# A change to a kernel

A Trainium2 kernel in Tile. Each change is traced through the code before it is run; then its result is given, and at the end why.

## The inputs

From the reference program:

~~~python
D_MODEL = 1024
BATCH = 1
SEQ = 512
DEPTH = 2
N_A = DEPTH // 2
N_B = DEPTH - N_A
CONV_WIDTH = 31
N_HEADS = 8
HEAD_DIM = 64
V_DIM = 2 * HEAD_DIM
QK_WIDTH = 2 * N_HEADS * HEAD_DIM
V_WIDTH = N_HEADS * V_DIM
N_BUCKETS = 32
MAX_DISTANCE = 128
Q_BLOCK = 128
N_EXPERTS = 16
N_GROUPS = 4
EXPERTS_PER_GROUP = N_EXPERTS // N_GROUPS
TOP_K = 2
D_EXPERT = 512
ALPHA = (2.0 * DEPTH) ** 0.25
BETA = (8.0 * DEPTH) ** -0.25
LN_EPS = 1e-5
kernel_name = "yoco_conformer_diffattn_grouped_moe"
_drawn_inputs = setup_inputs
def setup_inputs(seed: int = 0) -> dict:
    key = jax.random.key(seed)
    ks = jax.random.split(key, 32)
    nrm = jax.random.normal
    D, f32 = D_MODEL, jnp.float32
    w_kv_k = nrm(ks[9], (D, QK_WIDTH), f32) * D ** -0.5
    w_kv_v = nrm(ks[10], (D, V_WIDTH), f32) * D ** -0.5 * BETA
    return {
        "x": nrm(ks[0], (BATCH, SEQ, D), f32),
        "a_w_pw1": nrm(ks[1], (N_A, D, 2 * D), f32) * D ** -0.5,
        "a_b_pw1": 0.02 * nrm(ks[2], (N_A, 2 * D), f32),
        "a_w_dw": nrm(ks[3], (N_A, CONV_WIDTH, D), f32) * CONV_WIDTH ** -0.5,
        "a_b_dw": 0.02 * nrm(ks[4], (N_A, D), f32),
        "a_ln_g": 1.0 + 0.02 * nrm(ks[5], (N_A, D), f32),
        "a_ln_b": 0.02 * nrm(ks[6], (N_A, D), f32),
        "a_w_pw2": nrm(ks[7], (N_A, D, D), f32) * D ** -0.5 * BETA,
        "a_b_pw2": 0.02 * nrm(ks[8], (N_A, D), f32),
        "w_kv": jnp.concatenate([w_kv_k, w_kv_v], axis=1),
        "b_w_q": nrm(ks[11], (N_B, D, QK_WIDTH), f32) * D ** -0.5,
        "b_lambda": 0.1 * nrm(ks[12], (N_B, 4, HEAD_DIM), f32),
        "b_subln_g": 1.0 + 0.02 * nrm(ks[13], (N_B, V_DIM), f32),
        "b_w_o": nrm(ks[14], (N_B, V_WIDTH, D), f32) * V_WIDTH ** -0.5 * BETA,
        "rel_bias": 0.5 * nrm(ks[15], (N_BUCKETS, N_HEADS), f32),
        "ln_mix_g": 1.0 + 0.02 * nrm(ks[16], (DEPTH, D), f32),
        "ln_mix_b": 0.02 * nrm(ks[17], (DEPTH, D), f32),
        "ln_ffn_g": 1.0 + 0.02 * nrm(ks[18], (DEPTH, D), f32),
        "ln_ffn_b": 0.02 * nrm(ks[19], (DEPTH, D), f32),
        "router_w": nrm(ks[20], (D, N_EXPERTS), f32) * D ** -0.5,
        "router_bias": 0.01 * nrm(ks[21], (N_EXPERTS,), f32),
        "moe_w_gate": nrm(ks[22], (DEPTH, N_EXPERTS, D, D_EXPERT), f32) * D ** -0.5,
        "moe_w_up": nrm(ks[23], (DEPTH, N_EXPERTS, D, D_EXPERT), f32) * D ** -0.5,
        "moe_w_down": nrm(ks[24], (DEPTH, N_EXPERTS, D_EXPERT, D), f32) * D_EXPERT ** -0.5 * BETA,
    }
def setup_inputs(seed=0):
    import zlib
    import numpy as np
    out = dict(_drawn_inputs(seed))
    spreads = {}
    factors = {'a_b_pw1': 3.638, 'b_subln_g': 4.482}
    for name, (base, spread) in spreads.items():
        noise = np.random.default_rng([zlib.crc32(name.encode()), seed]).standard_normal(out[name].shape)
        drawn = base * np.exp(spread * noise) if base else spread * noise
        out[name] = __import__('jax').numpy.asarray(drawn.astype(out[name].dtype))
    for name, factor in factors.items():
        out[name] = (out[name] * factor).astype(out[name].dtype)
    return out
~~~

## The kernel

This version passes the check below. Parts that the changes do not touch are left out, as marked.

~~~python
import itertools
import math
from contextlib import ExitStack
import numpy as np
import concourse.bass as bass
import concourse.tile as tile
from concourse import mybir
from concourse._compat import with_exitstack
F32 = mybir.dt.float32
F32R = mybir.dt.float32r
F16 = mybir.dt.float16
I32 = mybir.dt.int32
AF = mybir.ActivationFunctionType
ALU = mybir.AluOpType
ET = mybir.EngineType
AX = mybir.AxisListType
PSUM = bass.MemoryType.PSUM
DRAM = bass.MemoryType.DRAM
P = 128
D = 1024
T = 512
NT = T // P
KC = D // P
TAPS = 31
HEADS = 8
E = 16
NG = 4
F = 512
EPS = 1e-5
ALPHA = 4.0 ** 0.25
# ... lines 31 to 36 stand in the diff
XL_LOW = "VVVVVVVV"
SEGS = {0: "G31", 1: "V31", 2: "V31", 3: "G31", 4: "V31", 5: "V31", 6: "P20 V11", 7: "P16 G6 V9"}
SEG_ORDER = (0, 1, 2, 3, 4, 5, 6, 7)
CV_BANKS = (4, 5, 6)
PE_BANKS = (0, 1, 2, 3)
STAT_BANKS = (2, 3, 7)
W1_LOW = "VVVVVVVVVVVVVVVV"
HL_LOW = "V"
W2_SLOT = (2, 3, 0, 1)
W2_LOW = "VVVVGGGG"
LN_LOW = "GGGGGGGG"
PRI = dict(x=0, w1=1, diag=1, prod=2, add=3, turn=3, w2=4, bp2=5, gw=5, conv=5, tiny=1, hh=1)
LN_PARTS = ((0, 1, 2), (3, 4), (5, 6), (7,))
C_ID, C_TRI, C_IOTA, C_TID, C_TIE, C_EXP, C_T16 = 0, 128, 256, 384, 388, 404, 420
C_W = 676
L_REL = 384
def shape_constants():
    c = np.zeros((P, C_W), np.float32)
    p = np.arange(P)
    c[:, C_ID:C_ID + P] = np.eye(P)
    c[:, C_TRI:C_TRI + P] = (p[:, None] < p[None, :])
    c[:, C_IOTA:C_IOTA + P] = p[None, :] + 1
    c[:, C_TID:C_TID + NT] = p[:, None] + P * np.arange(NT)[None, :]
    q = np.arange(4)
    c[:, C_TIE:C_TIE + 16] = np.where(q[None, :] < q[:, None], -2.0 ** -126, 0.0).reshape(1, -1)
    c[:, C_EXP:C_EXP + E] = np.arange(E)[None, :]
    e = np.arange(E)
    c[:, C_T16:C_T16 + E * E] = (e[None, :] < e[:, None]).astype(np.float32).reshape(1, -1)
    rel = 255 - np.arange(L_REL)
    n = np.maximum(rel, 0)
    nf = np.maximum(n, 1).astype(np.float32)
    large = 16 + (np.log(nf / 16) / math.log(8.0) * 16).astype(np.int32)
    bucket = np.where(n < 16, n, np.minimum(large, 31))
    oh = np.zeros((33, L_REL), np.float32)
    for i in range(L_REL):
        if rel[i] >= 0:
            oh[bucket[i], i] += 1
            oh[31, i] -= 1
        else:
            oh[32, i] = -BIG
    return c, oh
class Plan:
    BETWEEN, DMA = .2, 2.0
    def __init__(self):
        self.todo, self.writer, self.readers = [], {}, {}
    def add(self, eng, cost, fn, reads=(), writes=(), prio=0):
        i = len(self.todo)
        after = set()
        for k in reads:
            after.add(self.writer.get(k))
            self.readers.setdefault(k, set()).add(i)
        for k in writes:
            after.add(self.writer.get(k))
            after |= self.readers.pop(k, set())
            self.writer[k] = i
        after -= {None, i}
        self.todo.append((eng, cost, fn, after, (prio, i)))
    def run(self):
        n = len(self.todo)
        users = [[] for _ in range(n)]
        missing = [len(t[3]) for t in self.todo]
        for i, t in enumerate(self.todo):
            for j in t[3]:
                users[j].append(i)
# ... lines 101 to 103 left out
        while ready:
# ... lines 105 to 108 left out
            self.log.append((at, cost, eng, prio))
            if eng != "NONE":
                free[eng] = at + cost
            for j in users[i]:
# ... lines 113 to 116 left out
                if not missing[j]:
                    ready.append(j)
# ... lines 119 to 121 left out
        self.buf, self.at = buf, 0
    def tile(self, shape):
        n = math.prod(shape[1:])
        v = self.buf[0:shape[0], self.at:self.at + n]
        self.at += n
        return v.rearrange("p (a b) -> p a b", b=shape[2]) if len(shape) == 3 else v
@with_exitstack
def trunk(ctx: ExitStack, tc, x, a_w_pw1, a_b_pw1, a_w_dw, a_b_dw, a_ln_g, a_ln_b, a_w_pw2, a_b_pw2,
# ... lines 130 to 135 left out
    def nm(s):
        uid[0] += 1
        return f"{s}_{uid[0]}"
    cp = ctx.enter_context(tc.tile_pool(name="cp", bufs=1))
    ring = ctx.enter_context(tc.tile_pool(name="ring", bufs=4))
# ... lines 141 to 148 left out
    dr = ctx.enter_context(tc.tile_pool(name="dr", bufs=1, space=DRAM))
# ... lines 150 to 156 left out
    psum_plan(all=8)
    nxt = {}
    home = (ring, "raw", RAW)
    ways = [[home]]
    def load(src, shape):
        way = ways[-1]
        way.append(way.pop(0))
# ... lines 164 to 179 left out
    def piece(src, shape):
        return parts(load(src, shape))
# ... lines 182 to 187 left out
    def mm3(acc, sh, sl, mh, ml, first, last):
        PE.matmul(acc, sh, mh, start=first, stop=False)
        PE.matmul(acc, sh, ml, start=False, stop=False)
        return PE.matmul(acc, sl, mh, start=False, stop=last).ins
    xs = [dr.tile([T, D], F32, name=f"xs{i}") for i in range(2)]
    x1 = dr.tile([T, D], F32, name="x1")
    ys = [dr.tile([T, D], F32, name=f"ys{i}") for i in range(2)]
# ... lines 195 to 215 left out
    def rstd_of(dst, var, n, scale=None, eps=EPS):
        t = cp.tile([P, 8], F32, tag="rs_t", name=nm("rs_t"), bufs=4)
        if scale is None:
# ... lines 219 to 247 left out
    def store_rows(l, tsl, r):
        S.dma_start(xs[l][tsl], r)
        S.dma_start(ys[l][tsl], r)
# ... lines 251 to 273 left out
        nxt["aff"] = A.activation(aff, lg, AF.Sigmoid, scale=-1.0).ins
        sel = t4("sel", [P, NT, E])
        V.tensor_tensor(sel, aff, rb[:, None, :].to_broadcast([P, NT, E]), op=ALU.add)
        def ranks(name, key, n):
            full = [P, n, 4, 4]
            before = scratch[:, 0:n]
            V.tensor_tensor(before, key[:, :, None, :].to_broadcast(full), key[:, :, :, None].to_broadcast(full),
                            op=ALU.subtract)
            V.tensor_tensor(before, before, tie4[:, None].to_broadcast(full), op=ALU.is_gt)
            rank = t4(name, [P, n, 4])
            V.tensor_reduce(rank, before, axis=AX.X, op=ALU.add)
            return rank
        s4 = sel.rearrange("p t (g e) -> p (t g) e", g=NG)
        rank = ranks("rank", s4, NT * NG)
        o1 = t4("o1", [P, NT, E])
        V.scalar_tensor_tensor(o1.rearrange("p t (g e) -> p (t g) e", g=NG), rank, 2.0, s4, op0=ALU.is_lt, op1=ALU.mult)
        m1 = t4("gm1", [P, NT, 1])
        gs = t4("gs", [P, NT, NG])
        V.tensor_reduce(gs, o1.rearrange("p t (g e) -> p t g e", g=NG), axis=AX.X, op=ALU.add)
        gr = ranks("grank", gs, NT)
        V.tensor_scalar(gr, gr, 0.0, None, op0=ALU.is_equal)
        msk = t4("msk", [P, NT, E], F16)
        V.scalar_tensor_tensor(msk.rearrange("p t (g e) -> p (t g) e", g=NG), rank, 2.0,
                               gr.rearrange("p t g -> p (t g)")[:, :, None].to_broadcast([P, NT * NG, 4]),
                               op0=ALU.is_lt, op1=ALU.mult)
        pc = bank([P, NT + 1, E])
        PE.matmul(pc[:, 0:NT], tri16, msk, start=True, stop=False)
        for b in range(NT - 1):
            PE.matmul(pc[:, b + 1:NT], ones16, msk[:, b:b + 1].to_broadcast([P, NT - 1 - b, E]),
                      start=False, stop=(b == NT - 2))
        pos = t4("pos", [P, NT, E])
        V.scalar_tensor_tensor(pos, pc[:, 0:NT], 1.0, msk, op0=ALU.add, op1=ALU.mult)
        for b in range(NT):
            PE.matmul(pc[:, NT], ones16, msk[:, b], start=(b == 0), stop=(b == NT - 1))
        return dict(pos=pos, msk=msk, aff=aff, pc=pc, m1=m1, gt=o1)
    def route_gates(R):
        g, m1 = R["gt"], R["m1"]
        V.tensor_tensor(g, R["aff"], R["msk"], op=ALU.mult)
        V.tensor_reduce(m1, g, axis=AX.X, op=ALU.add)
        V.reciprocal(m1, m1)
        V.tensor_scalar(m1, m1, 1.0 / ALPHA, None, op0=ALU.mult)
        V.tensor_tensor(g, g, m1.to_broadcast([P, NT, E]), op=ALU.mult)
        gp = t4("gp", [P, NT, E, 3], F16)
        V.tensor_copy(gp[:, :, :, 0], g)
        for k in (1, 2):
            V.tensor_tensor(g, g, gp[:, :, :, k - 1], op=ALU.subtract)
            V.tensor_scalar(g, g, 4096.0, None, op0=ALU.mult)
            V.tensor_copy(gp[:, :, :, k], g)
        R["gp"] = gp
        cnt = t4("cnt", [P, E])
        V.tensor_copy(cnt, R["pc"][:, NT])
        nb = t4("nb", [P, E])
        nb2 = t4("nb2", [P, E])
        V.tensor_scalar(nb, cnt, float(P), None, op0=ALU.is_gt)
        for k in (2, 3):
            V.tensor_scalar(nb2, cnt, float(k * P), None, op0=ALU.is_gt)
            V.tensor_tensor(nb, nb, nb2, op=ALU.add)
        nx = t4("nx", [P, 1])
        V.tensor_reduce(nx, nb, axis=AX.X, op=ALU.add)
        nxi = t4("nxi", [P, 1], I32)
        V.tensor_copy(nxi, nx)
# ... lines 335 to 341 stand in the diff
            st.callback(ways.pop)
            xg_bufs = []
            def onehot(pcol):
                oh = mp.tile([P, NT, P], F16, tag="oh", name=nm("oh"), bufs=3)
# ... lines 346 to 360 stand in the diff
                V.tensor_tensor(sg[:, :n], t[:, :n], gps[:, :, 0], op=ALU.add)
                return sg
            def gather(ixcol, i):
                if i < 3:
                    xg_bufs.append(mp.tile([P, D], F32, name=f"xg{i}_{l}", tag=f"xg{i}", bufs=1))
                    G.memset(xg_bufs[i], 0.0)
                xg = xg_bufs[i % 3]
                G.indirect_dma_start(out=xg, out_offset=None, in_=xsrc[:, :],
                                     in_offset=bass.IndirectOffsetOnAxis(ap=ixcol, axis=0),
                                     bounds_check=T - 1, oob_is_err=False)
                return xg
            def transposed(xg):
                xh = mp.tile([P, KC, P], F32R, tag="xgh", name=nm("xgh"))
                xl = mp.tile([P, KC, P], F32R, tag="xgl", name=nm("xgl"))
                transpose_tokens(lambda h, pt: split(xh[:, 4 * h:4 * h + 4], xl[:, 4 * h:4 * h + 4], pt), xg, True)
                return xh, xl
            def halves_in(w, get=piece):
                if isinstance(w, list):
                    return [parts(r) for r in w]
                v = w.rearrange("(p j) f -> p j f", j=KC)
                return [get(v[:, 4 * h:4 * h + 4], [P, 4, F]) for h in range(2)]
            def halves_out(w):
                if isinstance(w, list):
                    return [parts(r.rearrange("p a b -> p (a b)").rearrange("p (j d) -> p j d", j=2)) for r in w]
                v = w.rearrange("(p j) d -> p j d", j=4)
                return [piece(v[:, 2 * h:2 * h + 2], [P, 2, D]) for h in range(2)]
            def project(xh, xl, w):
                acc = bank([P, F])
                for h in range(2):
                    wh, wl = w[h]
                    for j in range(4):
                        k = 4 * h + j
                        mm3(acc, xh[:, k], xl[:, k], wh[:, j], wl[:, j], k == 0, k == KC - 1)
                return acc
            def expert(wg, wu, wd, xT, ixcol, gcol):
                xh, xl = xT
                g = project(xh, xl, halves_in(wg))
                sg = mp.tile([P, F], F32, tag="sg", name=nm("sg"))
                A.activation(sg, g, AF.Silu)
                u = project(xh, xl, halves_in(wu))
                hh = mp.tile([P, F], F32, tag="hh", name=nm("hh"))
                V.tensor_tensor(hh, sg, u, op=ALU.mult)
                hT = mp.tile([P, 4, P], F32R, tag="hTh", name=nm("hTh"))
                hL = mp.tile([P, 4, P], F32R, tag="hTl", name=nm("hTl"))
                hv = hh.rearrange("t (p j) -> t j p", j=4)
                pt = tbank([P, 4, P])
                for j in range(4):
                    PE.transpose(pt[:, j], hv[:, j], ident)
                split(hT, hL, pt)
                wdp = halves_out(wd)
                y = mp.tile([P, D], F32, tag="y", name=nm("y"))
                accs = [bank([P, 512]) for _ in range(2)]
                for h in range(2):
                    wh, wl = wdp[h]
                    for n in range(2):
                        c = slice(n * 512, (n + 1) * 512)
                        for j in range(2):
                            k = 2 * h + j
                            mm3(accs[n], hT[:, k], hL[:, k], wh[:, j, c], wl[:, j, c], k == 0, k == 3)
                for n in range(2):
                    A.activation(y[:, n * 512:(n + 1) * 512], accs[n], AF.Copy, scale=gcol)
                G.indirect_dma_start(out=ydst[:, :], out_offset=bass.IndirectOffsetOnAxis(ap=ixcol, axis=0),
# ... lines 423 to 425 left out
            def find_rows(es, ohs):
                ips = tbank([P, len(es)])
                for k, e in enumerate(es):
                    ohs[e] = onehot(R["pos"][:, :, e:e + 1])
                    for b in range(NT):
                        PE.matmul(ips[:, k:k + 1], ohs[e][:, b], tidp[:, b:b + 1], start=(b == 0), stop=(b == NT - 1))
                t = slot_rows(ips, len(es))
                for k, e in enumerate(es):
                    rows[e] = t[:, k:k + 1]
            def find_gates(es, ohs):
                gps = tbank([P, len(es), 3])
                for k, e in enumerate(es):
                    for b in range(NT):
                        PE.matmul(gps[:, k], ohs[e][:, b], R["gp"][:, b, e], start=(b == 0), stop=(b == NT - 1))
                t = slot_gates(gps, len(es))
                for k, e in enumerate(es):
                    gate[e] = t[:, k:k + 1]
            xT, ohs = {}, {}
            nxt.pop("rows", None)
            find_rows([0], ohs)
            xT[0] = transposed(gather(rows[0], 0))
            find_rows([1], ohs)
            ahd = gather(rows[1], 1)
            route_gates(R)
            n_ovf = nc.values_load(R["nxi"][0:1, 0:1], min_val=0,
                                   max_val=MAX_EXTRA)
            find_gates([0, 1], ohs)
            def extra_block(j):
                def t(name, shape, dt=F32):
                    return mp.tile(shape, dt, tag=name, name=nm(name), bufs=1)
                nb = R["nb"]
                pre3 = t("pre3", [P, E, E])
                V.tensor_tensor(pre3, cs[:, C_T16 - P:C_T16 - P + E * E].rearrange("p (a b) -> p a b", a=E),
                                nb[:, None, :].to_broadcast([P, E, E]), op=ALU.mult)
                pre = t("pre", [P, E])
                V.tensor_reduce(pre, pre3, axis=AX.X, op=ALU.add)
                pin = t("pin", [P, E])
                V.tensor_tensor(pin, pre, nb, op=ALU.add)
                s1 = t("ovs1", [P, E])
                V.tensor_scalar(s1, pre, float(j), None, op0=ALU.is_le)
                hot = t("ovhot", [P, E])
                V.scalar_tensor_tensor(hot, pin, float(j), s1, op0=ALU.is_gt, op1=ALU.mult)
                ev = t("ovev", [P, 1])
                V.tensor_tensor(s1, hot, eidx, op=ALU.mult)
                V.tensor_reduce(ev, s1, axis=AX.X, op=ALU.add)
                ei = t("ovei", [P, 1], I32)
                V.tensor_copy(ei, ev)
                er = nc.values_load(ei[0:1, 0:1], engines=(ET.SP,), min_val=0, max_val=E - 1)
                V.tensor_scalar(s1, pre, -float(P), float(P * (j + 1)), op0=ALU.mult, op1=ALU.add)
                V.tensor_tensor(s1, s1, hot, op=ALU.mult)
                off = t("ovoff", [P, 1])
                V.tensor_reduce(off, s1, axis=AX.X, op=ALU.add)
                hot_b = hot[:, None, :].to_broadcast([P, NT, E])
                w3 = t("ovw3", [P, NT, E])
                pj = t("ovpj", [P, NT, 1])
                V.tensor_tensor(w3, R["pos"], hot_b, op=ALU.mult)
                V.tensor_reduce(pj, w3, axis=AX.X, op=ALU.add)
                V.tensor_scalar(pj, pj, off[:, 0:1], None, op0=ALU.subtract)
                gj = t("ovgj", [P, NT, 3], F16)
                gj32 = t("ovgj32", [P, NT, 3])
                for k in range(3):
                    V.tensor_tensor(w3, R["gp"][:, :, :, k], hot_b, op=ALU.mult)
                    V.tensor_reduce(gj32[:, :, k:k + 1], w3, axis=AX.X, op=ALU.add)
                V.tensor_copy(gj, gj32)
                oh = onehot(pj)
                ips = tbank([P, 1])
                gps = tbank([P, 1, 3])
                for b in range(NT):
# ... lines 494 to 502 stand in the diff
            def run_extra(j, blk):
                with tc.If(n_ovf > j):
                    if blk is None:
                        blk = extra_block(j)
                        blk["w"] = weights_of(blk["er"])
                    expert(*blk["w"], transposed(blk["xg"]), blk["ix"][:, 0:1], blk["sg"][:, 0:1])
                    if j + 1 < MAX_EXTRA:
                        run_extra(j + 1, None)
            def weights(e):
                w = [moe_w_gate[l, e], moe_w_up[l, e], moe_w_down[l, e]]
                return [[pre.pop(0), pre.pop(0)] if pre else v for v in w]
            groups = {0: [2, 3], 1: [4, 5, 6, 7], 5: [8, 9, 10, 11], 9: [12, 13, 14, 15]}
            first = None
            for e in range(E):
                if e in groups:
                    find_rows(groups[e], ohs)
                    find_gates(groups[e], ohs)
                cur = ahd
                if e + 2 < E:
                    ahd = gather(rows[e + 2], e + 2)
                with ExitStack() as order:
                    if e == 0:
# ... lines 525 to 545 stand in the diff
        layer_norm(r, g_bc, b_bc, EPS / ALPHA ** 2)
        return r
    def out_norm(l, st):
        p = st.enter_context(tc.tile_pool(name=f"on{l}", bufs=1, reuse_waits="tile"))
        return vec_bc(p, ln_ffn_g[l], f"gf{l}"), vec_bc(p, ln_ffn_b[l], f"bf{l}")
    def split_tasks(plan, hi, lo, src, n, hk, lk, sk, low="V", prio=0, lprio=None):
        plan.add("ACT", n / 1120 + .03, lambda: A.activation(hi, src, AF.Copy), sk, [hk], prio)
        name, eng, cost = dict(V=("DVE", V, n / 930 + .05), G=("POOL", G, n / 435 + .1))[low]
        plan.add(name, cost,
            lambda: eng.tensor_tensor(lo, src, hi.bitcast(F32), op=ALU.subtract), sk + [hk], [lk],
            prio if lprio is None else lprio)
    def rows_out(plan, l, b, z, zk, acc, turned, logit, rx, norm, wait=()):
        add = plan.add
        zs = [slice(512 * n, 512 * (n + 1)) for n in range(2)]
        for n in range(2):
            add("DVE", .6, lambda n=n: V.scalar_tensor_tensor(
                z[:, zs[n]], z[:, zs[n]], ALPHA, acc[n][0], op0=ALU.mult, op1=ALU.add), [acc[n][1], *wait], [(zk, n)])
        for n in range(2):
            pt, pk = turned[n]
            def turn(n=n, pt=pt):
                for j in range(4):
                    PE.transpose(pt[:, j], z[:, P * (4 * n + j):P * (4 * n + j + 1)], ident)
            add("PE", .85, turn, [(zk, n)], [pk], 1)
            add("ACT", .5, lambda n=n, pt=pt: A.activation(norm[rx][:, 4 * n:4 * n + 4], pt, AF.Copy), [pk, "late"],
                [(rx, n)])
        pl, lk = logit
        def logits():
            for j in range(KC):
                PE.matmul(pl, norm[rx][:, j], rterms[l][0][:, j], start=(j == 0), stop=(j == KC - 1))
        add("PE", .9, logits, [(rx, 0), (rx, 1)], [lk], 1)
        nk = ("norm", b)
        def stats():
            st = cp.tile([P, 2, 6], F32, tag="ln_st", name=nm("ln_st"), bufs=4)
            for n in range(2):
                V.bn_stats(st[:, n], z[:, zs[n]])
            norm["mv", b] = cp.tile([P, 2], F32, tag="ln_mv", name=nm("ln_mv"), bufs=4)
            V.bn_aggr(norm["mv", b], st)
            norm["rs", b] = cp.tile([P, 1], F32, tag="ln_rs", name=nm("ln_rs"), bufs=4)
            V.tensor_scalar(norm["rs", b], norm["mv", b][:, 1:2], EPS, None, op0=ALU.add)
        add("DVE", 1.5, stats, [(zk, 0), (zk, 1)], [nk])
        add("POOL", .5, lambda: G.tensor_tensor(norm["rs", b], norm["rs", b], mhalf[:, 0:1], op=ALU.pow), [], [nk])
        add("DVE", .3, lambda: negated_logits(l, lg[:, b], pl, norm["mv", b], norm["rs", b]), [nk, lk], [("lg", b)])
        for n in range(2):
            def affine(n=n):
                V.scalar_tensor_tensor(z[:, zs[n]], z[:, zs[n]], norm["mv", b][:, 0:1], norm["g"][:, zs[n]],
                                       op0=ALU.subtract, op1=ALU.mult)
                V.scalar_tensor_tensor(z[:, zs[n]], z[:, zs[n]], norm["rs", b][:, 0:1], norm["b"][:, zs[n]],
                                       op0=ALU.mult, op1=ALU.add)
            add("DVE", 1.4, affine, [nk, "ln_g", "ln_b"], [(zk, n)], 1)
        add("SP", 2.9, lambda: store_rows(l, slice(P * b, P * (b + 1)), z[:, 0:D]), [(zk, 0), (zk, 1)], [], 2)
    sb0, sb1, sm0, sm1 = ExitStack(), ExitStack(), ExitStack(), ExitStack()
    m0_stack, ma_stack, mb_stack = ExitStack(), ExitStack(), ExitStack()
    more0 = [(sm0.enter_context(raw_pool("right")), "b", 2)]
    m0 = m0_stack.enter_context(tc.tile_pool(name="m0", bufs=1, reuse_waits="tile"))
    xt = [m0.tile([P, D], F32, name=f"xt{b}") for b in range(NT)]
    xh = m0.tile([P, KC, T], F32R, name="xh0")
    xl = m0.tile([P, KC, T], F32R, name="xl0")
    ma = ma_stack.enter_context(tc.tile_pool(name="m0a", bufs=1, reuse_waits="tile"))
    h = ma.tile([P, KC, T + TAPS - 1], F32, name="hglu")
    wT = ma.tile([P, KC, 32], F32, name="wT")
    wTh = ma.tile([P, KC, 32], F32R, name="wTh")
# ... lines 607 to 611 left out
    yb = [more0[0][0].tile([P, 4, T], F32, tag="b", name=nm("yconv"), bufs=2) for _ in range(2)]
    y = [yb[c // 4][:, c % 4] for c in range(KC)]
    raws = [ring.tile([P, 2048], F32, tag="raw", name=nm("raw"), bufs=RAW) for _ in range(4)]
# ... lines 615 to 736 left out
    for q in range(4):
        for cc in range(2):
            c = 2 * q + cc
            two = []
            for g in range(2):
# ... lines 742 to 748 left out
                two.append(n)
# ... lines 750 to 798 left out
    def conv(c, segs):
# ... lines 800 to 802 left out
        at, w = None, 0
        for si, seg in enumerate(segs):
# ... lines 805 to 841 left out
            elif eng == "V":
                to = at[1] if at and at[0] == "bk" else next(cv_bank)
                for v in range(w, w + n):
                    dst = y[c] if v == w + n - 1 else bk[to]
                    dk = ("y", c) if v == w + n - 1 else ("bk", to)
                    if at is None:
# ... lines 848 to 856 left out
            else:
                for v in range(w, w + n):
                    if at is None:
# ... lines 860 to 908 left out
    def change():
        ma_stack.close()
        mb = mb_stack.enter_context(tc.tile_pool(name="m0b", bufs=1, reuse_waits="tile"))
        more0.insert(0, (sm0.enter_context(raw_pool("right")), "a", 2))
# ... lines 913 to 928 left out
    add("PE", .7, lambda: PE.matmul(bk[7][0:HEADS, 0:L_REL], late["rel"], late["rh"], start=True, stop=True),
        ["rel"], [("bk", 7)], 8)
    add("ACT", .4, lambda: A.activation(late["bb"], bk[7][0:HEADS, 0:L_REL], AF.Copy), [("bk", 7)], ["bb"], 3)
    add("SP", .5, lambda: S.dma_start(brel, late["bb"][:, None, :].to_broadcast([HEADS, P, L_REL])), ["bb"], [], 3)
    def pw2(b, n, ks):
        tsl = slice(P * b, P * (b + 1))
        for k in ks:
            s = W2_SLOT[2 * (k // 4) + n]
            wh, wl = v4(his[s]), v4(los[s])
            mm3(bk[2 * (b % 2) + n], xh[:, k, tsl], xl[:, k, tsl], wh[:, k % 4], wl[:, k % 4], k == 0, k == KC - 1)
    def w2_keys(k, n):
        s = W2_SLOT[2 * (k // 4) + n]
        return [(t, s, u) for t in ("hi", "lo") for u in [(k % 4) // 2]]
    add("NONE", 0, lambda: None, [], [("A", i) for i in range(4)] + a_keys + [(t, c) for t in ("sh", "sl") for c in range(KC)])
    for c in range(KC):
        add("DVE", .6, lambda c=c: V.tensor_tensor(y[c], y[c], bk[PM], op=ALU.subtract), [("bk", PM)], [("y", c)])
        add("DVE", .6, lambda c=c: V.tensor_tensor(y[c], y[c], bk[PR], op=ALU.mult), [("bk", PR)], [("y", c)])
        add("ACT", .5, lambda c=c: A.activation(y[c], y[c], AF.Silu, scale=vt[:, 24 + c:25 + c],
                                                bias=vt[:, 32 + c:33 + c]), ["table"], [("y", c)])
        split_tasks(plan, xh[:, c], xl[:, c], y[c], 512, ("sh", c), ("sl", c), [("y", c)], LN_LOW[c])
        for b in range(2):
            for n in range(2):
                add("PE", .645, lambda b=b, n=n, c=c: pw2(b, n, [c]), [("sh", c), ("sl", c)] + w2_keys(c, n),
                    [("bk", 2 * b + n)], 2)
    add("ACT", 1.3, lambda: load_sigmoid(vt[:, 0:1]), [], ["table"], 1)
    for b in rx:
        for n in range(2):
            if b >= 2:
                for k in range(0, KC, 2):
                    add("PE", 1.29, lambda b=b, n=n, k=k: pw2(b, n, [k, k + 1]),
                        [(t, j) for t in ("sh", "sl") for j in (k, k + 1)] + w2_keys(k, n),
                        [("bk", 2 * (b % 2) + n)], 2)
        rows_out(plan, 0, b, xt[b], ("xt", b), [(bk[n], ("bk", n)) for n in (2 * (b % 2), 2 * (b % 2) + 1)],
                 [(v4(bk[n]), ("bk", n)) for n in (6, 7)], (bk[4 + b % 2][:, 0:E], ("bk", 4 + b % 2)),
                 ("rx", b % 2), late)
    first0 = []
    def first_load(i):
        pool, tag, n = home if i < 4 else more0[(i - 4) // 2]
        raw = pool.tile([P, 4, F], F32, tag=tag, name=nm("raw"), bufs=n)
        w = (moe_w_gate, moe_w_up, moe_w_down)[i // 2 % 3][0, i // 6]
        if i // 2 % 3 < 2:
            S.dma_start(raw, w.rearrange("(p j) f -> p j f", j=KC)[:, 4 * (i % 2):4 * (i % 2) + 4])
        else:
            S.dma_start(raw.rearrange("p a b -> p (a b)").rearrange("p (j d) -> p j d", j=2),
                        w.rearrange("(p j) d -> p j d", j=4)[:, 2 * (i % 2):2 * (i % 2) + 2])
        first0.append(raw)
    for i in range(8):
        keys = [("raw", i)] if i < 4 else ["late"] if i < 6 else [("y", c) for c in range(4 * (i - 6), 4 * (i - 6) + 4)]
        add("SP", 2.91, lambda i=i: first_load(i), ["late"] if i >= 4 else [], keys + ["order"], 0)
    with tc.manual_schedule(engines={ET.PE, ET.DVE, ET.Activation, ET.Pool, ET.SP}):
        plan.run()
    psum_plan(mm=6, tp=2)
    R = route(lg, rank_room(late["rx", 0]))
    mb_stack.close()
    m0_stack.close()
    def qk_pieces(w, j, get=piece):
        v = w.rearrange("(k p) (m c) -> m p k c", p=P, m=2)
        return get([v[m][:, :, P * j:P * (j + 1)] for m in range(2)], [P, 2, KC, P])
    qk_w = dict(kT=w_kv[:, 0:D], qT=b_w_q[0])
    def ahead0():
        nxt["wv"] = dense_pieces(w_kv, D, load)
# ... lines 990 to 996 stand in the diff
    more1 = [(spv, "b", 2), (spk, "a", 2)]
    vv = [spv.tile([P, NT, 512], F32, tag="b", name=nm("vv"), bufs=2) for _ in range(2)]
    kq = [spk.tile([P, 2, 2, T], F32, tag="a", name=nm("kq"), bufs=2) for _ in range(2)]
    obs, xst, cst_, ats = ExitStack(), ExitStack(), ExitStack(), ExitStack()
    obp = obs.enter_context(tc.tile_pool(name="m1v", bufs=1, side="right", reuse_waits="tile"))
    ob = [obp.tile([P, HEADS, P], F32, name=f"ob{i}") for i in rx]
    xp = xst.enter_context(tc.tile_pool(name="m1x", bufs=1, side="right", reuse_waits="tile"))
    xh = xp.tile([P, KC, T], F32R, name="xh1")
    xl = xp.tile([P, KC, T], F32R, name="xl1")
    cb = cst_.enter_context(tc.tile_pool(name="cmb0", bufs=1, reuse_waits="tile"))
    xa = [cb.tile([P, KC, P], F32, name=nm("xa")) for _ in range(2)]
    raws = [*nxt["wv"], nxt["kT"], nxt["qT"]]
    his = [ring.tile([P, 2048], F32R, tag="hi", name=nm("hi")) for _ in range(4)]
    los = [ring.tile([P, 2048], F32R, tag="lo", name=nm("lo")) for _ in range(4)]
    psum_plan(all=8)
    bk = [pbank("all", [P, 512]) for _ in range(8)]
    lg = cp.tile([P, NT, E], F32, tag="lg", name=nm("lg"))
    late = {}
    plan = Plan()
    add = plan.add
    TP, PO, MM = 4, 5, (6, 7)
    def flat(t):
        n = len(t.shape)
        return t if n == 2 else t.rearrange({3: "p a b -> p (a b)", 4: "p a b c -> p (a b c)"}[n])
    def out_piece(w, c0, hf):
        return lambda raw: S.dma_start(v4(raw), w[:, c0:c0 + 512].rearrange("(h j p) c -> h p j c", h=2, p=P)[hf])
    def qk_piece(name, j):
        def get(raw):
            dst = raw.rearrange("p (m k c) -> p m k c", m=2, k=KC)
            v = qk_w[name].rearrange("(k p) (m c) -> m p k c", p=P, m=2)
            for m in range(2):
                S.dma_start(dst[:, m], v[m][:, :, P * j:P * (j + 1)])
        return get
    pieces = [("V", 0, 0), ("V", 0, 1), ("K", 0), ("Q", 0), ("K", 1), ("Q", 1), ("V", 1, 0), ("V", 1, 1),
              ("K", 2), ("Q", 2), ("K", 3), ("Q", 3), ("O", 0, 0), ("O", 0, 1), ("O", 1, 0), ("O", 1, 1)]
    slot = {p: i % 4 for i, p in enumerate(pieces)}
    def weight_load(p):
        s = slot[p]
        get = {"V": lambda: out_piece(w_kv, D + 512 * p[1], p[2]), "O": lambda: out_piece(b_w_o[0], 512 * p[1], p[2]),
               "K": lambda: qk_piece("kT", p[1]), "Q": lambda: qk_piece("qT", p[1])}[p[0]]()
        add("SP", 2.91, lambda: get(flat(raws[s])), [], [("raw", s)])
    def weight_parts(p, low):
        s = slot[p]
        for u in range(2):
            v = slice(1024 * u, 1024 * (u + 1))
            split_tasks(plan, his[s][:, v], los[s][:, v], flat(raws[s])[:, v], 1024, ("hi", s, u), ("lo", s, u),
                        [("raw", s)], low[u], 3)
    def w_keys(p, u):
        return [(t, slot[p], u) for t in ("hi", "lo")]
    for i, p in enumerate(pieces[:4]):
        weight_parts(p, W_LOW[2 * i:2 * i + 2])
    for b in rx:
        r = ob[b].rearrange("p a b -> p (a b)")
        okeys = [("ob", b, j) for j in range(4)]
        add("SP", 1.46, lambda b=b, r=r: S.dma_start(r, ys[0][P * b:P * (b + 1)]), [], okeys)
    for b in rx:
        r = ob[b].rearrange("p a b -> p (a b)")
        okeys = [("ob", b, j) for j in range(4)]
        st = cp.tile([P, 2, 6], F32, tag="ln_st", name=nm("ln_st"), bufs=4)
        mv = cp.tile([P, 2], F32, tag="ln_mv", name=nm("ln_mv"), bufs=4)
        rs = cp.tile([P, 1], F32, tag="ln_rs", name=nm("ln_rs"), bufs=4)
# ... lines 1058 to 1096 left out
        at = ats.enter_context(tc.tile_pool(name="m1a", bufs=1, reuse_waits="tile"))
# ... lines 1098 to 1245 left out
            hs = slice(h0, h0 + nh)
            tb = T2[t2_at[0] % 2]
            t2_at[0] += 1
            pt = v4(bk[tb])[:, 0:nh]
            def turn(h0=h0, nh=nh, pt=pt):
                for k in range(nh):
                    PE.transpose(pt[:, k], ob[i][:, h0 + k], ident)
            add("PE", .213 * nh, turn, [("o", i, h0 + k) for k in range(nh)], [("bk", tb)], 1)
            add("ACT", .1 + .1 * nh, lambda hs=hs, pt=pt: A.activation(late["oh"][q][:, hs], pt, AF.Copy,
                                                                      scale=sub[:, 0:1]),
                [("bk", tb), "late"], [("oh", q, h0)], 1)
            add("DVE", .06 + .15 * nh, lambda hs=hs, pt=pt: V.scalar_tensor_tensor(
                late["ol"][q][:, hs], pt, sub[:, 0:1], late["oh"][q][:, hs].bitcast(F32), op0=ALU.mult,
                op1=ALU.subtract), [("bk", tb), ("oh", q, h0)], [("ol", q, h0)], 1)
    def zt(i):
        return late["z"] if i == NT - 1 else ob[i + 1].rearrange("p a b -> p (a b)")
    def project_out(i):
        q = i % 2
        add("SP", 1.46, lambda: S.dma_start(zt(i), x1[P * i:P * (i + 1)]), [("x1", i), "late"],
            [("o", i + 1, h) for h in range(HEADS) if i < NT - 1] + [(("z", i), 0), (("z", i), 1)], 0)
        for n in range(2):
            for k in range(KC):
                p = ("O", n, k // 4)
                g = 0 if k < 4 else 4 if k < 6 else 6
                add("PE", .645, lambda n=n, k=k, s=slot[p]: mm3(
                    bk[MM[n]], late["oh"][q][:, k], late["ol"][q][:, k], v4(his[s])[:, k % 4], v4(los[s])[:, k % 4],
                    k == 0, k == KC - 1), [("oh", q, g), ("ol", q, g)] + w_keys(p, (k % 4) // 2), [("bk", MM[n])], 2)
    def close_rows(i):
        rows_out(plan, 1, i, Later(lambda: zt(i)), ("z", i), [(bk[m], ("bk", m)) for m in MM],
                 [(v4(bk[t]), ("bk", t)) for t in T2], (bk[PO][:, 256:256 + E], "pl"), "rx", late)
    turned_out(3)
    for i in (2, 1, 0):
        attend(3, [i])
        project_out(i + 1)
        turned_out(i)
        close_rows(i + 1)
    project_out(0)
    close_rows(0)
    add("ACT", 1.3, lambda: load_sigmoid(nlam[:, 0:1]), [("sm", k, m) for k in range(4) for m in range(2)], [], 0)
    first1 = []
    def first_load(i):
        pool, tag, n = order1[i]
        raw = pool.tile([P, 4, F], F32, tag=tag, name=nm("raw"), bufs=n)
        w = (moe_w_gate, moe_w_up, moe_w_down)[i // 2 % 3][1, i // 6]
        if i // 2 % 3 < 2:
            S.dma_start(raw, w.rearrange("(p j) f -> p j f", j=KC)[:, 4 * (i % 2):4 * (i % 2) + 4])
        else:
            S.dma_start(raw.rearrange("p a b -> p (a b)").rearrange("p (j d) -> p j d", j=2),
                        w.rearrange("(p j) d -> p j d", j=4)[:, 2 * (i % 2):2 * (i % 2) + 2])
        first1.append(raw)
    order1 = [more1[0], more1[1], home, home, home, home, more1[1], more1[0]]
    where = [[("vv", 0, b) for b in rx], [("kq", 0, a, m) for a in range(2) for m in range(2)]] \
        + [[("raw", s)] for s in range(4)] + [[("kq", 1, a, m) for a in range(2) for m in range(2)],
                                              [("vv", 1, b) for b in rx]]
    for i in range(8):
        add("SP", 2.91, lambda i=i: first_load(i), [], where[i] + ["order"], 1)
    with tc.manual_schedule(engines={ET.PE, ET.DVE, ET.Activation, ET.Pool, ET.SP}):
        plan.run()
    ats.close()
    psum_plan(mm=6, tp=2)
    R = route(lg, rank_room(late["rx"]))
# ... lines 1307 to 1313 stand in the diff
            S.dma_start(out[0, P * b:P * (b + 1)], r)
    sb1.close()
    sm1.close()
    pst.close()
_INS = ["x", "a_w_pw1", "a_b_pw1", "a_w_dw", "a_b_dw", "a_ln_g", "a_ln_b", "a_w_pw2", "a_b_pw2",
        "w_kv", "b_w_q", "b_lambda", "b_subln_g", "b_w_o", "rel_bias",
        "ln_mix_g", "ln_mix_b", "ln_ffn_g", "ln_ffn_b",
        "router_w", "router_bias", "moe_w_gate", "moe_w_up", "moe_w_down"]
def kernel(**inputs):
    import concourse.bacc as bacc
    from concourse.bass_utils import run_bass_kernel_spmd
    nc = bacc.Bacc("TRN2", target_bir_lowering=False, num_devices=1)
    arrays, args = {}, []
    cst, relhot = shape_constants()
    for name in _INS + ["cst", "relhot"]:
        a = np.ascontiguousarray({"cst": cst, "relhot": relhot}[name] if name in ("cst", "relhot") else inputs[name])
        arrays[f"in_{name}"] = a
        args.append(nc.dram_tensor(f"in_{name}", a.shape, mybir.dt.from_np(a.dtype), kind="ExternalInput").ap())
    args.append(nc.dram_tensor("out", (1, T, D), F32, kind="ExternalOutput").ap())
    with tile.TileContext(nc) as tc:
        trunk(tc, *args)
    r = run_bass_kernel_spmd(nc, [arrays], core_ids=[0])
    return r.results[0]["out"]
~~~

## The check

Each version is built for the chip and then run in the instruction-level simulator with its race detector on. The run must end, and the outputs must be finite and agree with the reference within bounds. A version can fail by a data race, a semaphore race, a deadlock, NaN or inf, wrong values, a read of memory that it has not written, or a refusal by the build. The simulator fills memory that was never written with NaN and refuses most reads of bytes that still belong to an earlier tile. Tile gives a tile its slot at its first write; tiles of one tag take their slots in the order in which the code first writes them, while other ready work may be reordered; a deadlock over slots is found when the kernel is built.

## Change 1, to the kernel above

~~~diff
--- before.py
+++ after.py
@@ -31,6 +31,7 @@
 LAM0 = 0.8 - 0.6 * math.exp(-0.3 * 1)
 BIG = 1.0e30
 MAX_EXTRA = 7
+EXTRA_AT = 7
 RAW = 4
 SPLITS = 2
 W_LOW = "VV" * 16
@@ -335,7 +336,7 @@
         R["nb"], R["nxi"] = nb, nxi
     def raw_pool(side=None):
         return tc.tile_pool(name=nm("raw"), bufs=1, reuse_waits="tile", **({"side": side} if side else {}))
-    def moe(l, R, xsrc, ydst, more, order, pre, ahead):
+    def moe(l, R, xsrc, ydst, order, spare, pre, ahead):
         with ExitStack() as st:
             mp = st.enter_context(tc.tile_pool(name=f"moe{l}", bufs=2, reuse_waits="tile"))
             ways.append(list(order))
@@ -346,15 +347,15 @@
                 V.tensor_tensor(oh, iota1[:, None, :].to_broadcast([P, NT, P]),
                                 pcol.to_broadcast([P, NT, P]), op=ALU.is_equal)
                 return oh
-            def slot_rows(ips, n):
+            def slot_rows(ips, n, tag="", bufs=8):
                 pad = mp.tile([P, 4], F32, tag="pad", name=nm("pad"))
                 V.tensor_scalar(pad[:, :n], ips, 0.0, 4096.0, op0=ALU.is_equal, op1=ALU.mult)
-                ix = mp.tile([P, 4], I32, tag="ix", name=nm("ix"), bufs=8)
+                ix = mp.tile([P, 4], I32, tag="ix" + tag, name=nm("ix"), bufs=bufs)
                 ins = V.scalar_tensor_tensor(ix[:, :n], ips, -1.0, pad[:, :n], op0=ALU.add, op1=ALU.add)
                 nxt.setdefault("rows", ins.ins)
                 return ix
-            def slot_gates(gps, n):
-                sg = mp.tile([P, 4], F32, tag="sgate", name=nm("sgate"), bufs=8)
+            def slot_gates(gps, n, tag="", bufs=8):
+                sg = mp.tile([P, 4], F32, tag="sgate" + tag, name=nm("sgate"), bufs=bufs)
                 t = mp.tile([P, 4], F32, tag="sgt", name=nm("sgt"))
                 V.tensor_scalar(t[:, :n], gps[:, :, 2], 2.0 ** -24, None, op0=ALU.mult)
                 V.scalar_tensor_tensor(t[:, :n], gps[:, :, 1], 2.0 ** -12, t[:, :n], op0=ALU.mult, op1=ALU.add)
@@ -494,9 +495,9 @@
                     PE.matmul(ips, oh[:, b], tidp[:, b:b + 1], start=(b == 0), stop=(b == NT - 1))
                 for b in range(NT):
                     PE.matmul(gps[:, 0], oh[:, b], gj[:, b], start=(b == 0), stop=(b == NT - 1))
-                ix = slot_rows(ips, 1)
-                sg = slot_gates(gps, 1)
-                xg = gather(ix[:, 0:1], E + j)
+                ix = slot_rows(ips, 1, "x", 1)
+                sg = slot_gates(gps, 1, "x", 1)
+                xg = gather(ix[:, 0:1], EXTRA_AT + 3)
                 return dict(er=er, ix=ix, sg=sg, xg=xg)
             def weights_of(er):
                 return [w[l, bass.ds(er, 1)].rearrange("o a b -> (o a) b") for w in (moe_w_gate, moe_w_up, moe_w_down)]
@@ -525,21 +526,16 @@
                         order.enter_context(tc.issue_after(nxt["rows"]))
                         order.enter_context(tc.issue_after(nxt["aff"]))
                     expert(*weights(e), xT[e], rows[e], gate[e])
+                if e == EXTRA_AT - 1:
+                    first = extra_block(0)
+                if e == EXTRA_AT:
+                    ways.append([spare])
+                    first["w"] = weights_of(first["er"])
+                    run_extra(0, first)
+                    ways.pop()
                 if e + 1 < E:
                     xT[e + 1] = transposed(cur)
-                if e == E - 2:
-                    first = extra_block(0)
-            ways.append([home])
             ahead()
-            first["w"] = weights_of(first["er"])
-            n = 1 if ahead is ahead0 else 2
-            if n == 1:
-                ways[-1] = more[:1]
-            for i in range(n):
-                first["w"][i] = halves_in(first["w"][i], load)
-            ways[-1] = more[2 - n:]
-            run_extra(0, first)
-            ways.pop()
     def combine(pool, ysrc, tb, g_bc, b_bc):
         r = pool.tile([P, D], F32, tag="cr", name=nm("cr"), bufs=4)
         nxt["load"] = S.dma_start(r, ysrc[P * tb:P * (tb + 1)])
@@ -990,7 +986,7 @@
         for name in ("kT", "qT"):
             nxt[name] = qk_pieces(qk_w[name], 0, load)
     gf, bf = out_norm(0, sb0)
-    moe(0, R, xs[0], ys[0], more0, [home] * RAW + [more0[0]] * 2 + [more0[1]] * 2, first0, ahead0)
+    moe(0, R, xs[0], ys[0], [home] * RAW + [more0[0]] * 2 + [more0[1]] * 2, more0[0], first0, ahead0)
     sm0.close()
     spv, spk = raw_pool("right"), raw_pool("right")
     spv, spk = (sm1.enter_context(p) for p in (spv, spk))
@@ -1307,7 +1303,7 @@
     xst.close()
     obs.close()
     gf, bf = out_norm(1, sb1)
-    moe(1, R, xs[1], ys[1], more1, order1, first1, lambda: None)
+    moe(1, R, xs[1], ys[1], order1, more1[1], first1, lambda: None)
     with tc.tile_pool(name="cmb1", bufs=1, reuse_waits="tile") as cb:
         for b in range(NT):
             r = combine(cb, ys[1], b, gf, bf)
~~~

### Trace

1. The diff, in order.
 - A constant `EXTRA_AT = 7` is added.
 - `moe` now takes `order, spare`, where it took `more, order`.
 - `slot_rows` and `slot_gates` gain `tag` and `bufs`; the defaults keep "ix" and "sgate" with 8 slots.
 - `extra_block` uses "ixx" and "sgatex" with one slot each, and gathers with index `EXTRA_AT + 3` = 10 where it had `E + j`.
 - In the expert loop, `extra_block(0)` moves to e = 6 and `run_extra` to e = 7, both ahead of `transposed(cur)`. The tail after the loop keeps only `ahead()`.
 - Both calls of `moe` pass the new arguments.

2. Arguments. Layer 0 passes the order list and `more0[0]`; layer 1 passes `order1` and `more1[1]`, which is `(spk, "a", 2)`. Each is a (pool, tag, bufs) tuple, the same form as `home`. `ways.append([spare])` gives `load` a one-entry list, and `way.append(way.pop(0))` rotates it harmlessly. The body of `load` is left out. `more` has no remaining use in `moe`, so no name is undefined.

3. Slots for indices. `find_rows` runs for [0], [1] and the groups at e = 0, 1, 5 and 9: six "ix" tiles against 8 slots. The group for e = 9 is written after the extras. With the old shared tag, up to seven extras could have wrapped onto live tiles; separate tags remove that. "ixx" has one slot: block j's tile is last read by the scatter in `expert`, and block j+1's tile is written afterwards inside the nested `If`. In code order the reader precedes the new writer, so the printed order holds no cycle. How a release crosses an `If` is not printed. The added space is 64 bytes per partition, offset by the unchanged pools.

4. Weight slots. At e = 7 expert 7 has been issued before `run_extra`, so its raw tiles already have all their readers. Inside the `If`, gate, up and down take two pieces each from the spare tag with 2 slots: gate's two pieces are split by `parts` and can free before up's two are needed. The rotation is popped afterwards, and expert 8 resumes the order list. `first["w"]` now holds raw access patterns, and `halves_in` takes its non-list branch, as nested blocks did already. The register `er` is loaded for SP only; `first["w"]` is formed right before its use. Does any issuing engine differ? The load lines are left out; nested blocks already use that path.

5. PSUM: `extra_block` takes `tbank` tiles for `ips` and `gps`, both consumed by `slot_rows` and `slot_gates` before the next `tbank`. Two tiles of "tp", as before. Matmul groups for `ips` and `gps` sit in separate tiles, so neither start flag clears the other's bits.

6. Token buffers, by hand. `gather(…, i)` writes `xg_bufs[i % 3]`.
 - Before the loop: gather 0 goes to buffer 0 and is transposed; gather 1 goes to buffer 1 as `ahd`.
 - e = 0: `cur` is gather 1 (buffer 1), `ahd` is gather 2 (buffer 2), then `xT[1]` is made from buffer 1.
 - e = 5: `cur` is gather 6 (buffer 0), `ahd` is gather 7 (buffer 1), and `xT[6]` comes from buffer 0.
 - e = 6: `cur` is gather 7 (buffer 1), `ahd` is gather 8 (buffer 2). Expert 6 runs.
 - Then `first = extra_block(0)` gathers with index 10, and 10 % 3 = 1: buffer 1.
 - Only after that comes `xT[e + 1] = transposed(cur)`, which reads buffer 1.

7. Is the overwrite closed by a new tile or by a copy? `i < 3` is false for 10, so no fresh tile or memset is made; `cur` is the same tile object. Tile orders the second gather's write before the transposes by dependency, so there is no race, only a faithful read of the overwritten rows. In the earlier code `extra_block(0)` stood after `transposed(cur)` at e = 14 and used 16 % 3 = 1, while gather 15 was in buffer 0. Nothing was lost there.

8. Does the overwrite change bytes? If no expert holds more than 128 tokens, `nb` is zero, `hot` is zero and `pj` is zero. `iota1` begins at 1, so the one-hot is empty and `ips` is 0. Then `ix` = -1 + 4096 = 4095, above `bounds_check=T - 1`, and `oob_is_err=False` leaves buffer 1 alone. In that case `xT[7]` is right. With an overflow of k tokens, the first k rows of buffer 1 receive tokens of the overfull expert, while `rows[7]` and `gate[7]` still name expert 7's tokens. Their contribution is then computed from the wrong `x`.

9. Does a draw overflow? The mean count is 512·2/16 = 64. In layer 0 tokens are nearly independent, with spread about 8, so 128 is not reached. In layer 1 the attention output is normalised and scaled by `b_subln_g` times 4.482. Averages over many keys share a component between tokens, and sub-normalisation lifts it to a size comparable with `ALPHA * x`. Roughly 10 to 15 per cent of the variance may be common, which shifts expert logits by 0.3 to 0.4. The favoured expert then lands near 120 to 150 tokens, so the threshold is plausibly crossed but not certainly. The earlier code loaded some of the first extra block's weights ahead unconditionally, which would be waste if it never ran.

10. Later places. At e = 7, `cur` is gather 8 (buffer 2) and `ahd` gather 9 (buffer 0), so the extra block in buffer 1 survives until `run_extra`. Nested blocks gather into buffer 1 after its transposes. At e = 8, gather 10 writes buffer 1 after the extras. All these are ordered and correct. Of the removed tail, only prefetch of weights is lost; `ahead()` still runs.

11. Weighing. The one fault found is the overwrite of `xg_bufs[1]` before `transposed(cur)` at e = 6. It yields finite but wrong values for up to k tokens of expert 7, and only when some expert exceeds 128 tokens. No earlier hang or refusal follows from printed lines. The forecast is wrong values, with a substantial chance of passing if the draws never overflow.

Verdict before the run: it gives wrong values (chance of passing: 36 in 100).

### Result

The version deadlocked.

~~~text
DeadlockException: Deadlock detected!
Tile ix_431_3450 (needed by I-3392, BassTileConditionalBlock from kernel.py::505) is waiting for a slot of tag 'ixx' of pool 'moe0' (bufs=1); all of that tag's slots are held by ix_348_3060.
If the tiles on a line above must be live at the same time, raise bufs= for their tag or give some of them another tag.
  line 1329, in kernel: with tile.TileContext(nc) as tc:
~~~

## Trying a fix

The message says that the conditional block I-3392, `with tc.If(n_ovf > j)` at line 505, needs a slot of 'ixx' for ix_431_3450 while ix_348_3060 holds the only one. `extra_block(0)` writes the holder outside the `If`; its last reader, the scatter of `expert`, stands inside. Its slot evidently returns only after the outer block, which must first place the nested block's `ix`: a cycle, set off by `slot_rows(ips, 1, "x", 1)`. "sgatex" repeats it. Each tag needs one slot for the outside tile and one for the nested tiles. Nested `y` tiles already recycle two slots. `find_rows` writes six tiles, `find_gates` five, so defaults of 6 pay for the space. Step 6's overwrite is mended too, by gathering after `transposed(cur)`.

~~~diff
--- before.py
+++ after.py
@@ -348,5 +348,5 @@
                                 pcol.to_broadcast([P, NT, P]), op=ALU.is_equal)
                 return oh
-            def slot_rows(ips, n, tag="", bufs=8):
+            def slot_rows(ips, n, tag="", bufs=6):
                 pad = mp.tile([P, 4], F32, tag="pad", name=nm("pad"))
                 V.tensor_scalar(pad[:, :n], ips, 0.0, 4096.0, op0=ALU.is_equal, op1=ALU.mult)
@@ -355,5 +355,5 @@
                 nxt.setdefault("rows", ins.ins)
                 return ix
-            def slot_gates(gps, n, tag="", bufs=8):
+            def slot_gates(gps, n, tag="", bufs=6):
                 sg = mp.tile([P, 4], F32, tag="sgate" + tag, name=nm("sgate"), bufs=bufs)
                 t = mp.tile([P, 4], F32, tag="sgt", name=nm("sgt"))
@@ -496,6 +496,6 @@
                 for b in range(NT):
                     PE.matmul(gps[:, 0], oh[:, b], gj[:, b], start=(b == 0), stop=(b == NT - 1))
-                ix = slot_rows(ips, 1, "x", 1)
-                sg = slot_gates(gps, 1, "x", 1)
+                ix = slot_rows(ips, 1, "x", 2)
+                sg = slot_gates(gps, 1, "x", 2)
                 xg = gather(ix[:, 0:1], EXTRA_AT + 3)
                 return dict(er=er, ix=ix, sg=sg, xg=xg)
@@ -527,6 +527,4 @@
                         order.enter_context(tc.issue_after(nxt["aff"]))
                     expert(*weights(e), xT[e], rows[e], gate[e])
-                if e == EXTRA_AT - 1:
-                    first = extra_block(0)
                 if e == EXTRA_AT:
                     ways.append([spare])
@@ -536,4 +534,6 @@
                 if e + 1 < E:
                     xT[e + 1] = transposed(cur)
+                if e == EXTRA_AT - 1:
+                    first = extra_block(0)
             ahead()
     def combine(pool, ysrc, tb, g_bc, b_bc):
~~~

The outside tile keeps one slot and each nested tile takes the other, freed by its own block's scatter before the next block. Slots per kind stay at eight, 6 + 2, as in the passing kernel. Gather 7 is transposed before index 10 writes buffer 1, and gather 9 goes to buffer 0. What remains is a possible second cycle, over the weight pieces of the spare tag or another tag that the first stop hid. A pass is likelier than not. Chance of passing: 75 in 100.

The patched version deadlocked.

~~~text
DeadlockException: Deadlock detected!
Tile ix_431_3450 (needed by I-3392, BassTileConditionalBlock from kernel.py::505) is waiting for a slot of tag 'ixx' of pool 'moe0' (bufs=2); only 1 of that tag's slots is held (by ix_352_3076), but this control-flow block can't start until as many are free as its body uses.
If the tiles on a line above must be live at the same time, raise bufs= for their tag or give some of them another tag.
  line 1329, in kernel: with tile.TileContext(nc) as tc:
~~~

### A second try, on top of the first

The run shows that the first patch fell short. The tag was right, the count was not. Only ix_352_3076, the outside tile of `extra_block(0)`, holds a slot of 'ixx', yet block I-3392 cannot start until as many slots are free as its body uses. The body holds six nested `ix` tiles, j = 1 to 6, and evidently uses both slots, so with one held the demand of two is never met. The holder is read by the scatter inside the outer `If` around it and cannot be freed first. A repair has to keep the outside tile out of the tags that the body writes. Block 0 therefore keeps "ixx" and "sgatex", and nested blocks take "ixn" and "sgaten", one slot each. Raising the count instead would need seven slots per tag to be safe.

~~~diff
--- before.py
+++ after.py
@@ -496,6 +496,6 @@
                 for b in range(NT):
                     PE.matmul(gps[:, 0], oh[:, b], gj[:, b], start=(b == 0), stop=(b == NT - 1))
-                ix = slot_rows(ips, 1, "x", 2)
-                sg = slot_gates(gps, 1, "x", 2)
+                ix = slot_rows(ips, 1, "n" if j else "x", 1)
+                sg = slot_gates(gps, 1, "n" if j else "x", 1)
                 xg = gather(ix[:, 0:1], EXTRA_AT + 3)
                 return dict(er=er, ix=ix, sg=sg, xg=xg)
~~~

Nothing outside the `If` now holds a slot of "ixn" or "sgaten", and the nested tiles of one tag follow one another as `pre3` does with its single slot: each is last read before the next nested `If`. The slot total stays 6 + 1 + 1 per kind, so no space is added. The risk left is a hidden cycle over the spare weight tag, whose two slots the body needs free; expert 7 has used its pieces by then. Chance of passing: 83 in 100.

The patched version passed the check.

The run confirms that separate tags for block 0 and the nested blocks clear the build's deadlock; the patched version was not run on a chip. It cures the fault and keeps the change's early places. It gives up an earlier start of the extra gather, now behind `transposed(cur)`. That move and the defaults cut from 8 to 6 were not tested alone. The first cause's "Each tag needs one slot for the outside tile and one for the nested tiles" is false for a shared tag of two. The second try's "A repair has to keep the outside tile out of the tags that the body writes" is too strong: the kernel before the change shares "ix" between the two, with 8 slots, and passes. No message names 'sgatex'; its part is inferred from the like lines of `slot_gates`, and its tag was changed together with the other.

## Why change 1 failed

Tile schedules everything inside an `If` as one discrete unit. The second message adds that such a block starts only when as many slots of a tag are free as its body uses, so here block 0's tile, written before the outer `If` and last read inside it, has to come on top of what the nested block I-3392 uses. In the kernel before the change, "ix" and "sgate" had `bufs=8`, room for block 0 and six nested blocks.

On a chip. The build stops while the instructions are being ordered, so no program exists and nothing reaches a chip.

The trace in hindsight. Step 3 went wrong. It reached the right place but closed it with "In code order the reader precedes the new writer, so the printed order holds no cycle". That assumed a slot can pass from reader to writer in the middle of an `If`, although the holder was written before the `If`. The printed pair `first = extra_block(0)` and `run_extra(0, first)`, with `bufs` of 1, shows this. Step 3's claim that extras could have "wrapped onto live tiles" is also false: Tile makes a tile wait for a slot. So is its remark that the added space is "offset by the unchanged pools": a pool that stays the same gives no space back.

Steps 6 to 8 describe a second fault that is really in the changed code: index `EXTRA_AT + 3` = 10 and gather 7 share buffer 1, and `transposed(cur)` comes later. By step 8's arithmetic it bites only on an overflow. The patched version gathers after `transposed(cur)`, which removes it by the code. Step 9's estimate of an overflow had no computed count behind it. Step 11 is false where it says that no earlier hang or refusal follows from printed lines, and its forecast of wrong values rested on that.

To carry over. When a change cuts the `bufs` of a tag used inside a Tile `If`, moves tiles to a new tag, or moves a tile's first write ahead of the `If`, look for a tile of that tag written before the `If` and last read inside it. That tile keeps its slot until the whole `If` is placed, because the `If` is scheduled as one unit, and an `If` nested inside it that does not use that tile cannot start until as many slots are free as its body uses. One slot more need not be enough, since the body may use that one too. Give the outside tile a tag of its own, or, to be safe, a count that covers it and every tile of the tag inside the `If`, nested blocks included; no run here shows whether a smaller count above two would do.
